# A change to a kernel

A Trainium2 kernel in Tile for eight cores. Each change is traced through the code before it is run; then its result is given, and at the end why.

## The inputs

From the reference program:

~~~python
D_MODEL = 1024
BATCH = 1
SEQ = 1024
DEPTH = 2
D_MIX = D_MODEL
GLA_HEADS = 4
GLA_WIDTH = D_MIX // 2
GLA_DV = GLA_WIDTH // GLA_HEADS
GLA_DK = GLA_DV // 2
GLA_LOWRANK = 16
GLA_TAU = 16.0
GLA_CHUNK = 64
DIL_HEADS = 4
DIL_WIDTH = D_MIX - GLA_WIDTH
DIL_HD = DIL_WIDTH // DIL_HEADS
DIL_PATTERNS = ((128, 1), (512, 4), (2048, 16))
ROPE_THETA = 10000.0
EPS = 1e-6
IN_SIZES = (GLA_HEADS * GLA_DK, GLA_HEADS * GLA_DK, GLA_WIDTH, GLA_WIDTH, GLA_LOWRANK,
            DIL_WIDTH, DIL_WIDTH, DIL_WIDTH, DIL_WIDTH)
IN_COLS = sum(IN_SIZES)
kernel_name = "hybrid_gla_dilated_parallel_heads"
_drawn_inputs = setup_float32
def setup_float32(seed: int = 0) -> dict:
    key = jax.random.key(0)
    ks = jax.random.split(key, 14)
    f = jnp.float32
    nrm = lambda k, shape, s: jax.random.normal(k, shape, f) * s
    return {
        "x": nrm(ks[0], (BATCH, SEQ, D_MODEL), 1.0),
        "c": nrm(ks[1], (BATCH, D_MODEL), 1.0),
        "w_ada": nrm(ks[2], (DEPTH, D_MODEL, 3 * D_MODEL), D_MODEL ** -0.5),
        "b_ada": nrm(ks[3], (DEPTH, 3 * D_MODEL), 0.02),
        "g_pre": 1.0 + nrm(ks[4], (DEPTH, D_MODEL), 0.02),
        "w_in": nrm(ks[5], (DEPTH, D_MODEL, IN_COLS), D_MODEL ** -0.5),
        "w_gate_up": nrm(ks[6], (DEPTH, GLA_LOWRANK, GLA_HEADS * GLA_DK), GLA_LOWRANK ** -0.5),
        "b_gate_up": nrm(ks[7], (DEPTH, GLA_HEADS * GLA_DK), 0.1),
        "g_gla": 1.0 + nrm(ks[8], (DEPTH, GLA_WIDTH), 0.02),
        "g_dil": 1.0 + nrm(ks[9], (DEPTH, DIL_WIDTH), 0.02),
        "w_out": nrm(ks[10], (DEPTH, D_MIX, D_MODEL), D_MIX ** -0.5),
        "g_post": 1.0 + nrm(ks[11], (DEPTH, D_MODEL), 0.02),
    }
def setup_float32(seed=0):
    import zlib
    import numpy as np
    out = dict(_drawn_inputs(seed))
    spreads = {}
    factors = {'g_gla': 4.886, 'g_dil': 5.12, 'g_post': 3.809}
    for name, (base, spread) in spreads.items():
        noise = np.random.default_rng([zlib.crc32(name.encode()), seed]).standard_normal(out[name].shape)
        drawn = base * np.exp(spread * noise) if base else spread * noise
        out[name] = __import__('jax').numpy.asarray(drawn.astype(out[name].dtype))
    for name, factor in factors.items():
        out[name] = (out[name] * factor).astype(out[name].dtype)
    return out
def setup_inputs():
    return {k: jnp.asarray(v).astype(jnp.bfloat16) for k, v in setup_float32(0).items()}
~~~

## The kernel

This version passes the check below.

~~~python
import contextlib
import numpy as np
import ml_dtypes
import concourse.bass as bass
from concourse import mybir
from concourse.libnrt import PhysicalAddress
from concourse.replica_groups import get_dma_mask_from_physical, get_hbm_peer, logical_to_physical_core_id
BF = mybir.dt.bfloat16
F32 = mybir.dt.float32
ACT = mybir.ActivationFunctionType
ALU = mybir.AluOpType
AX = mybir.AxisListType
GROUPS = [list(range(8))]
EPS = 1e-6
NEG = -1e30
def input_shard_spec():
    r8 = ("core_a", "core_b", "hbm")
    return {
        "x": (None, r8, None),
        "w_ada": (None, None, r8),
        "b_ada": (None, r8),
    }
def make_tables():
    n = np.arange(128)
    u, tm = n // 64, n % 64
    same = u[:, None] == u[None, :]
    le = tm[:, None] <= tm[None, :]
    tb = (same & le) / 16.0
    te = (same & ~le) / 16.0
    ind = np.stack([(u == 0), (u == 1)], 1) / 16.0
    amask = (same & le).astype(np.float32)
    ident = np.eye(128)
    rot = np.zeros((128, 128))
    for m in range(64):
        rot[m + 64, m] = -1.0
        rot[m, m + 64] = 1.0
    ones = np.ones((128, 128))
    mean = np.full((128, 128), 1.0 / 128.0)
    q = np.arange(128)[:, None]
    k = np.arange(128)[None, :]
    own_add, own_c = [], []
    for dl in (3, 2, 1, 0):
        d = 128 * dl + q - k
        c = ((d >= 0) & (d <= 64)).astype(int) + ((d >= 0) & (d <= 256) & (d % 2 == 0)) + ((d >= 0) & (d % 8 == 0))
        own_add.append(np.where(c > 0, 0.0, NEG))
        own_c.append(c.T.astype(np.float32))
    own_c += [np.ones((128, 128)), np.ones((128, 128))]
    oth = []
    for s in range(2):
        row = []
        for dl in (1, 0):
            dist = 2 * (128 * dl + q - k) + 2 * s - 1
            row.append(np.where((dist >= 0) & (dist <= 128), 0.0, NEG))
        oth.append(np.concatenate(own_add + row, 1))
    cst = np.concatenate([tb, -tb, te, ind, amask, ident, rot, ones, mean] + own_c, 1)
    f = 10000.0 ** (-np.arange(0, 128, 2, dtype=np.float64) / 128.0)
    cs = np.zeros((2, 128, 1024))
    for par in range(2):
        ang = np.concatenate([f, f])[:, None] * (2 * np.arange(512) + par)[None, :]
        cs[par, :, :512] = np.cos(ang)
        cs[par, :, 512:] = np.sin(ang)
    b = ml_dtypes.bfloat16
    return cst.astype(b), np.stack(oth, 0).astype(b), cs.astype(b)
O_TB, O_NB, O_TE, O_IND = 0, 128, 256, 384
O_AM = 386
O_ID = O_AM + 128
O_ROT = O_ID + 128
O_ONE = O_ROT + 128
O_MEAN = O_ONE + 128
O_C = O_MEAN + 128
O_END = O_C + 768
def kernel(tc, ins, outs):
    nc = tc.nc
    x_d, out_d = ins["x"], outs[0]
    cst_np, oth_np, cs_np = make_tables()
    idn_d = nc.inline_tensor(np.eye(128).astype(ml_dtypes.bfloat16), name="idn_tab")
    cst_d = nc.inline_tensor(cst_np, name="cst_tab")
    oth_d = nc.inline_tensor(oth_np, name="oth_tab")
    cs_d = nc.inline_tensor(cs_np, name="cs_tab")
    flag_d = nc.inline_tensor(np.stack([np.zeros((128, 1)), np.ones((128, 1))]).astype(np.float32), name="flag_tab")
    pid = nc.partition_id()
    s_ = pid % 2
    h_ = pid // 2
    half_ = pid // 4
    with contextlib.ExitStack() as es:
        es.enter_context(tc.manual_schedule(engines={mybir.EngineType.PE, mybir.EngineType.SP}))
        es.enter_context(nc.allow_low_precision("bf16 compute"))
        es.enter_context(nc.allow_non_contiguous_dma("small vectors"))
        P1 = es.enter_context(tc.sbuf_pool(name="p1", bufs=1))
        P2 = es.enter_context(tc.sbuf_pool(name="p2", bufs=1))
        P3 = es.enter_context(tc.sbuf_pool(name="p3", bufs=2))
        PB = es.enter_context(tc.psum_pool(name="pb", bufs=2))
        PS = es.enter_context(tc.psum_pool(name="ps", bufs=4))
        def ps(dt=F32):
            return PS.tile([128, 512 if dt == F32 else 1024], dt, name="bank")
        def ps2():
            return PB.tile([128, 1024], F32, name="wide")
        nc.scalar.preload_act_table_set("natural_log_exp_and_others")
        modT = [P1.tile([128, 8, 3], F32, name=f"modT{l}") for l in range(2)]
        hP = [[P1.tile([128, 2, 8, 128], BF, name=f"hP{l}_{i}") for i in range(4)] for l in range(2)]
        stR = [P1.tile([64, 8, 128], BF, name=f"stR{l}") for l in range(2)]
        rg = [P1.tile([128, 8, 128], BF, name=f"rg{l}") for l in range(2)]
        rd = [P1.tile([128, 8, 64], BF, name=f"rd{l}") for l in range(2)]
        kX = [P1.tile([128, 512], BF, name=f"kX{l}") for l in range(2)]
        vX = [P1.tile([128, 4, 128], BF, name=f"vX{l}") for l in range(2)]
        fin = [P1.tile([128, 7, 256], BF, name=f"fin{i}") for i in range(4)]
        for i in range(4):
            nc.gpsimd.memset(fin[i][:].rearrange("p r f -> p (r f)").bitcast(F32), 0.0)
        shared = [t[:] for t in (modT + hP[0] + hP[1] + stR + rg + rd + fin + kX + vX)]
        xb = P1.tile([128, 1024], BF, name="xb")
        vecC = P1.tile([8, 128], BF, name="vecC")
        vecA = P1.tile([22, 128], BF, name="vecA")
        vecB = P1.tile([20, 128], BF, name="vecB")
        idn = P1.tile([128, 128], BF, name="idn")
        wa = [P1.tile([128, 8, 384], BF, name=f"wa{l}", tag="wa") for l in range(2)]
        cst = P1.tile([128, O_END], BF, name="cst")
        csr = P1.tile([128, 1024], BF, name="csr")
        mk = P1.tile([128, 768], BF, name="mk")
        flag = P1.tile([128, 1], F32, name="flag")
        W = [{nm: P1.tile([128, 8, 320 if nm == "G" else 128], BF, name=f"W{nm}{l}") for nm in "GKQzZV"} for l in range(2)]
        wlr = [P1.tile([128, 8, 16], BF, name=f"wlr{l}") for l in range(2)]
        wup = [P1.tile([16, 64], BF, name=f"wup{l}") for l in range(2)]
        bgz = [P1.tile([128, 64], BF, name=f"bgz{l}") for l in range(2)]
        wo = [[P1.tile([128, 4, 1024], BF, name=f"wo{l}_{i}", tag=f"wo{i}") for i in range(2)] for l in range(2)]
        gate_t = [P1.tile([128, 4], BF, name=f"gate_t{l}") for l in range(5)]
        epst = P1.tile([128, 1], F32, name="epst")
        nc.vector.memset(epst[:], EPS)
        warm = P1.tile([128, 512], BF, name="warm")
        nc.vector.memset(warm[:], 0.0)
        zero8 = P1.tile([64, 8], F32, name="zero8")
        nc.vector.memset(zero8[:], 0.0)
        dd = P1.tile([64, 9], F32, name="dd")
        nc.vector.memset(dd[:, 0:1], 1.0)
        kend = P1.tile([128, 4, 2, 64], BF, name="kend")
        nc.gpsimd.memset(kend[:], 0.0)
        dz = P1.tile([64, 64, 8], F32, name="dz")
        nc.gpsimd.memset(dz[:], 0.0)
        for l in range(2):
            nc.vector.memset(bgz[l][:], 0.0)
        SEG = {"q": (0, 64), "k": (256, 64), "v": (512, 128), "z": (1024, 128),
               "K": (2064, 128), "Q": (1552, 128), "V": (2576, 128), "Z": (3088, 128)}
        GOFF = {"q": 0, "k": 64, "v": 192}
        def load_seg(eng, l, names):
            wv = ins["w_in"][l].rearrange("(k p) c -> p k c", p=128)
            for nm in names:
                off, n = SEG[nm]
                dst = W[l]["G"][:, :, GOFF[nm]:GOFF[nm] + n] if nm in GOFF else W[l][nm][:]
                eng.dma_start(out=dst, in_=wv[:, :, bass.ds(h_ * n + off, n)])
        def load_lr(eng, l):
            wv = ins["w_in"][l].rearrange("(k p) c -> p k c", p=128)
            eng.dma_start(out=wlr[l][:], in_=wv[:, :, 1536:1552])
            eng.dma_start(out=wup[l][:], in_=ins["w_gate_up"][l][:, bass.ds(h_ * 64, 64)])
            eng.dma_start(out=bgz[l][0:1, :], in_=ins["b_gate_up"][l:l + 1, bass.ds(h_ * 64, 64)])
        nc.sync.dma_start(out=xb[:], in_=x_d[0])
        nc.scalar.dma_start(out=idn[:], in_=idn_d[:, :])
        nc.scalar.dma_start(out=wa[0][:], in_=ins["w_ada"][0].rearrange("(k p) c -> p k c", p=128))
        nc.sync.dma_start(out=vecC[:], in_=ins["c"][0].rearrange("(k p) -> k p", p=128))
        nc.sync.dma_start(out=vecA[0:16, :], in_=ins["g_pre"].rearrange("l (k p) -> (l k) p", p=128))
        nc.sync.dma_start(out=vecA[16:22, :], in_=ins["b_ada"].rearrange("l (k p) -> (l k) p", p=128))
        load_lr(nc.sync, 0)
        load_seg(nc.sync, 0, "qkv")
        nc.sync.dma_start(out=vecB[0:16, :], in_=ins["g_post"].rearrange("l (k p) -> (l k) p", p=128))
        nc.sync.dma_start(out=vecB[16:18, :], in_=ins["g_gla"][:, bass.ds(h_ * 128, 128)])
        nc.sync.dma_start(out=vecB[18:20, :], in_=ins["g_dil"][:, bass.ds(h_ * 128, 128)])
        def after(dst, src):
            nc.vector.tensor_copy(dst, src)
        def late_loads(src):
            after(W[0]["K"][0:1, 0, 0:4], src)
            load_seg(nc.sync, 0, "K")
            nc.sync.dma_start(out=cst[:, 0:O_C], in_=cst_d[:, 0:O_C])
            load_seg(nc.sync, 0, "Q")
            nc.sync.dma_start(out=csr[:], in_=cs_d[bass.ds(s_, 1), :, :].rearrange("a p n -> p (a n)"))
            nc.sync.dma_start(out=flag[:], in_=flag_d[bass.ds(s_, 1), :, :].rearrange("a p n -> p (a n)"))
            load_seg(nc.sync, 0, "VzZ")
            nc.sync.dma_start(out=mk[:], in_=oth_d[bass.ds(s_, 1), :, :].rearrange("a p n -> p (a n)"))
            nc.sync.dma_start(out=cst[:, O_C:O_END], in_=cst_d[:, O_C:O_END])
            load_wo(0, 0)
        def gate(i, src):
            nc.sync.dma_start(out=gate_t[i][0:src.shape[0], :], in_=src)
        def load_wo(l, hf):
            e = slice(4 * hf, 4 * hf + 4)
            nc.sync.dma_start(out=wo[l][hf][:], in_=ins["w_out"][l].rearrange("(k p) c -> p k c", p=128)[:, e, :])
        ident = idn[:]
        om = P1.tile([128, 256], BF, name="om")
        nc.vector.memset(om[:, 0:128], 1.0)
        nc.vector.memset(om[:, 128:256], 1.0 / 128.0)
        onesm = om[:, 0:128]
        meanm = om[:, 128:256]
        cc = es.enter_context(tc.collective(replica_groups=GROUPS, shared_outs=shared, sems=24))
        sems = list(cc.sems)
        def bcast(dst, src, **kw):
            sem = sems.pop(0)
            inc = cc.remote_dma_broadcast_einops(dst, src, remote_sem=sem, **kw)
            cc.wait_inc(sem, inc, acquire=[dst])
        def to_partner(dst, src):
            sem = sems.pop(0)
            for arm in tc.SwitchCoreId([mybir.EngineType.Pool], n=128):
                peer = get_hbm_peer(arm.pa)
                cc.remote_dma(dst, src, remote_sem=sem, pid=peer.peer_pid, routing_id=peer.peer_routing_id,
                              dma_engine_mask=peer.peer_dma_mask)
            cc.wait_inc(sem, 16, acquire=[dst])
        def rstd_of(ss, n, name):
            t = P2.tile([128, 1], F32, name=name + "_a")
            nc.scalar.activation(t[:], ss, ACT.Ln, scale=1.0 / n, bias=epst[:])
            o = P2.tile([128, 1], F32, name=name + "_b")
            nc.scalar.activation(o[:], t[:], ACT.Exp, scale=-0.5)
            return o
        cT = P1.tile([128, 8], F32, name="cT")
        VT = P1.tile([128, 50], F32, name="VT")
        sc = P1.tile([128, 8], BF, name="c_s")
        def cond_vector():
            pv0 = ps(BF)
            nc.tensor.transpose(pv0[:, 0:8], vecC[:], idn[0:8, 0:8])
            nc.vector.tensor_copy(cT[:], pv0[:, 0:8])
            pv2 = ps(BF)
            nc.tensor.transpose(pv2[:, 0:22], vecA[:], idn[0:22, 0:22])
            e = P1.tile([128, 8], F32, name="c_e")
            nc.scalar.activation(e[:], cT[:], ACT.Exp, scale=-1.0)
            nc.scalar.activation(e[:], e[:], ACT.Ln, bias=1.0)
            r = P1.tile([128, 8], F32, name="c_r")
            nc.scalar.activation(r[:], e[:], ACT.Exp, scale=-1.0)
            nc.vector.tensor_tensor(sc[:], cT[:], r[:], ALU.mult)
            nc.vector.tensor_copy(VT[:, 8:30], pv2[:, 0:22])
        def vec_late():
            pv1 = ps(BF)
            nc.tensor.transpose(pv1[:, 0:20], vecB[:], idn[0:20, 0:20])
            nc.vector.tensor_copy(VT[:, 30:50], pv1[:, 0:20])
        mods = {}
        def mod_mine(l):
            pm = ps()
            for m in range(3):
                for k in range(8):
                    nc.tensor.matmul(pm[:, m:m + 1], wa[l][:, k, m * 128:(m + 1) * 128], sc[:, k:k + 1],
                                     start=(k == 0), stop=(k == 7))
            mm = P1.tile([128, 3], F32, name=f"mod_mine{l}")
            nc.vector.tensor_tensor(mm[:], pm[:, 0:3], VT[:, 24 + 3 * l:27 + 3 * l], ALU.add)
            bcast(modT[l][:], mm[:], repeat="R p f -> S p R f")
        def mod_use(l):
            mt = modT[l][:].rearrange("p a b -> p (a b)")
            gs = P1.tile([128, 8], F32, name=f"gs{l}")
            nc.vector.scalar_tensor_tensor(gs[:], mt[:, 8:16], 1.0, VT[:, 8 + 8 * l:16 + 8 * l], ALU.add, ALU.mult)
            ggc = P1.tile([128, 8], BF, name=f"ggc{l}")
            mods[l] = (mt, gs, ggc)
        def gate_bcast(l):
            ggc = mods[l][2]
            ggb = P1.tile([128, 1024], BF, name=f"ggb{l}", tag="ggb")
            for hf in range(2):
                pg = ps()
                for d in range(4):
                    e = hf * 4 + d
                    nc.tensor.matmul(pg[:, d * 128:(d + 1) * 128], ggc[:, e:e + 1].to_broadcast([128, 128]), ident,
                                     start=True, stop=True)
                nc.scalar.copy(ggb[:, hf * 512:(hf + 1) * 512], pg[:])
            return ggb
        def fold_a(l):
            plr = ps(BF)
            for k in range(8):
                nc.tensor.transpose(plr[0:16, k * 128:(k + 1) * 128], wlr[l][:, k, :], ident)
            lrT = P2.tile([16, 1024], BF, name="lrT")
            nc.vector.tensor_copy(lrT[:], plr[0:16, 0:1024])
            return lrT
        def fold_b(l, lrT):
            pwz = ps()
            for k in range(8):
                nc.tensor.matmul(pwz[:, k * 64:(k + 1) * 64], lrT[:, k * 128:(k + 1) * 128], wup[l][:], start=True, stop=True)
            nc.vector.tensor_copy(W[l]["G"][:, :, 128:192], pwz[:].rearrange("p (k c) -> p k c", k=8))
        def turn(parts):
            pt = [ps(), ps()]
            for k in (0, 4, 1, 5, 2, 6, 3, 7):
                c = slice(k * 128, (k + 1) * 128)
                for n, (xbf, dg) in enumerate(parts):
                    nc.tensor.matmul(pt[k // 4][:, (k % 4) * 128:(k % 4 + 1) * 128], xbf[:, c], dg[:],
                                     start=(n == 0), stop=(n == len(parts) - 1))
            return pt
        def send_h(l, pt):
            mt, gs, _ = mods[l]
            hm = P1.tile([128, 4, 2, 128], BF, name=f"hm{l}", tag="hm")
            for i in range(4):
                nc.scalar.activation(hm[:, i, 0, :], pt[0][:, i * 128:(i + 1) * 128], ACT.Identity,
                                     bias=mt[:, i:i + 1], scale=gs[:, i:i + 1])
                k = i + 4
                nc.vector.tensor_scalar(hm[:, i, 1, :], pt[1][:, i * 128:(i + 1) * 128], gs[:, k:k + 1], mt[:, k:k + 1],
                                        ALU.mult, ALU.add)
                bcast(hP[l][i][:], hm[:, i], repeat="R p k f -> S p k R f")
            return hm
        def keep_busy(n, lh=None):
            pw = ps()
            for _ in range(n):
                nc.tensor.matmul(pw[:], ident if lh is None else lh, warm[:], start=True, stop=True)
        def silu_gate(pz, g, name):
            e = P2.tile([128, 512], F32, name="sg_e", tag="sg_e")
            nc.scalar.activation(e[:], pz[:], ACT.Exp, scale=-1.0)
            nc.scalar.activation(e[:], e[:], ACT.Ln, bias=1.0)
            r = P2.tile([128, 512], BF, name="sg_r")
            nc.scalar.activation(r[:], e[:], ACT.Exp, scale=-1.0)
            zg = P2.tile([128, 512], BF, name=name, tag=name)
            nc.vector.scalar_tensor_tensor(zg[:], pz[:], g, r[:], ALU.mult, ALU.mult)
            return zg
        def layer(l, xt, sxx, last, mid, late, residual, at_state, at_rg, at_rd):
            w = W[l]
            wG = w["G"]
            order = [0, 4, 1, 5, 2, 6, 3, 7]
            def hk(k):
                return hP[l][k % 4][:, k // 4]
            def own(k):
                return hk(k).rearrange("p r (j q) -> p (r j) q", q=2)[:, :, bass.ds(s_, 1)].rearrange("p a q -> p (a q)")
            pg = ps2()
            pgv = pg[:].rearrange("p (t c) -> p t c", t=4)
            gvp = ps()
            pk = ps()
            pq = ps()
            def k_proj(i):
                nc.tensor.matmul(pk[:], w["K"][:, order[i], :], own(order[i]), start=(i == 0), stop=(i == 7))
            def q_proj(i):
                nc.tensor.matmul(pq[:], w["Q"][:, order[i], :], own(order[i]), start=(i == 0), stop=(i == 7))
            for i, k in enumerate(order):
                if l == 1 and i >= 2:
                    k_proj(i - 2)
                    q_proj(i - 2)
                for t in range(4):
                    lh = hk(k)[:, bass.ds(4 * s_ + t, 1), :].rearrange("p a f -> p (a f)")
                    nc.tensor.matmul(pgv[:, t, 0:192], lh, wG[:, k, 0:192], start=(i == 0 and t % 2 == 0), stop=False)
                    nc.tensor.matmul(gvp[:, t * 128:(t + 1) * 128], lh, wG[:, k, 192:320],
                                     start=(i == 0 and t == 0), stop=(i == 7 and t == 3))
            for t in range(4):
                nc.tensor.matmul(pgv[:, t, 128:192], onesm, bgz[l][:], start=False, stop=(t % 2 == 1))
            la_a = P2.tile([128, 4, 64], F32, name="la_a")
            nc.scalar.activation(la_a[:], pgv[:, :, 128:192], ACT.Abs)
            nc.scalar.activation(la_a[:], la_a[:], ACT.Exp, scale=-1.0)
            nc.scalar.activation(la_a[:], la_a[:], ACT.Ln, bias=1.0)
            la = P2.tile([128, 4, 64], BF, name="la")
            nc.vector.scalar_tensor_tensor(la[:], pgv[:, :, 128:192], 0.0, la_a[:], ALU.min, ALU.subtract)
            for i in range(6 if l == 1 else 0, 8):
                k_proj(i)
            kb = P2.tile([128, 512], BF, name="kb")
            nc.scalar.copy(kb[:], pk[:])
            for i in range(6 if l == 1 else 0, 8):
                q_proj(i)
            qb = P2.tile([128, 512], BF, name="qb")
            nc.vector.tensor_copy(qb[:], pq[:])
            def rotate_in(src):
                ra = P3.tile([128, 512], BF, name="ra")
                rc = P3.tile([128, 512], BF, name="rc")
                nc.vector.tensor_tensor(ra[:], src, csr[:, 0:512], ALU.mult)
                nc.vector.tensor_tensor(rc[:], src, csr[:, 512:1024], ALU.mult)
                return ra, rc
            rk0 = rotate_in(kb[:])
            rq = rotate_in(qb[:])
            gv = P2.tile([128, 4, 128], BF, name="gv")
            nc.vector.tensor_copy(gv[:].rearrange("p t c -> p (t c)"), gvp[:])
            nc.vector.tensor_tensor(mods[l][2][:], mods[l][0][:, 16:24], VT[:, 30 + 8 * l:38 + 8 * l], ALU.mult)
            pe = ps2()
            laf = la[:].rearrange("p t c -> p (t c)")
            def decay():
                nc.tensor.matmul(pe[:, 512:768], cst[:, O_TE:O_TE + 128], laf, start=True, stop=True)
                for i, o in enumerate((O_TB, O_NB)):
                    nc.tensor.matmul(pe[:, i * 256:(i + 1) * 256], cst[:, o:o + 128], laf, start=True, stop=True)
                for t in range(4):
                    nc.tensor.matmul(pe[0:64, 768 + 2 * t:770 + 2 * t], la[:, t, :], cst[:, O_IND:O_IND + 2], start=True, stop=True)
            pv_ = ps()
            def v_block(b):
                for i, k in enumerate(order):
                    lh = hk(k)[:, 2 * b:2 * b + 2, :].rearrange("p r (j q) -> p (r j) q", q=2)[:, :, bass.ds(s_, 1)]
                    nc.tensor.matmul(pv_[:, b * 128:(b + 1) * 128], lh.rearrange("p a q -> p (a q)"), w["V"][:, k, :],
                                     start=(i == 0), stop=(i == 7))
            def rotate(rin, name, scale=None):
                ra, rc = rin
                pr = ps()
                nc.tensor.matmul(pr[:], ident, ra[:], start=True, stop=False)
                nc.tensor.matmul(pr[:], cst[:, O_ROT:O_ROT + 128], rc[:], start=False, stop=True)
                o = P2.tile([128, 512], BF, name=name)
                if scale is not None:
                    nc.scalar.mul(o[:], pr[:], scale)
                else:
                    nc.scalar.copy(o[:], pr[:])
                return o
            v_block(0)
            v_block(1)
            decay()
            kO = rotate(rk0, "kO")
            to_partner(kX[l][:], kO[:])
            E = P2.tile([128, 3, 4, 64], F32, name="E")
            nc.scalar.activation(E[:].rearrange("p i t c -> p (i t c)"), pe[:, 0:768], ACT.Exp)
            nc.scalar.activation(dd[:, 1:9], pe[0:64, 768:776], ACT.Exp)
            nc.scalar.activation(dz[:, :, 1:8], pe[0:64, 769:776].unsqueeze(1).to_broadcast([64, 64, 7]), ACT.Exp)
            for u in range(2):
                r = slice(64 * u, 64 * u + 64)
                nc.vector.tensor_tensor(kend[r, :, u, :], pgv[r, :, 64:128], E[r, 2], ALU.mult)
            qke = P2.tile([128, 4, 2, 64], BF, name="qke")
            nc.vector.tensor_tensor(qke[:], pgv[:, :, 0:128].rearrange("p t (i c) -> p t i c", i=2),
                                    E[:, 0:2].rearrange("p i t c -> p t i c"), ALU.mult)
            v_block(2)
            v_block(3)
            qT = rotate(rq, "qT", 128.0 ** -0.5)
            vr = P2.tile([128, 4, 128], BF, name="vr")
            nc.scalar.copy(vr[:].rearrange("p b f -> p (b f)"), pv_[:])
            to_partner(vX[l][:], vr[:])
            pcs = ps2()
            for n in range(8):
                for b in range(2):
                    nc.tensor.matmul(pcs[0:64, b * 512:(b + 1) * 512].rearrange("p (v n) -> p v n", n=8)[:, :, n],
                                     kend[:, n // 2, n % 2, :], gv[:, n // 2, b * 64:(b + 1) * 64], start=True, stop=True)
            ptq = ps(BF)
            for t in range(4):
                nc.tensor.transpose(ptq[:, t * 128:(t + 1) * 128], qke[:, t].rearrange("p i c -> p (i c)"), ident)
            qeT = P2.tile([64, 512], BF, name="qeT")
            nc.scalar.mul(qeT[:], ptq[0:64, 0:512], 0.125)
            keT = P2.tile([64, 512], BF, name="keT")
            nc.scalar.copy(keT[:], ptq[64:128, 0:512])
            Sb = P2.tile([64, 1024], BF, name="Sb")
            for b in range(2):
                c = slice(b * 512, (b + 1) * 512)
                nc.vector.tensor_tensor_scan(Sb[:, c], dz[:].rearrange("p v n -> p (v n)"), pcs[0:64, c], 0.0, ALU.mult, ALU.add)
            Sv = Sb[:].rearrange("p (v n) -> p v n", n=8)
            st = P1.tile([64, 128], BF, name=f"st{l}")
            nc.vector.tensor_copy(st[:], Sv[:, :, 7])
            bcast(stR[l][:], st[:], repeat="R p f -> S p R f")
            at_state()
            D = P2.tile([64, 8], F32, name="D")
            nc.vector.tensor_tensor_scan(D[:], dd[:, 0:8], zero8[:], flag[0:64, :], ALU.mult, ALU.add)
            qdT = P2.tile([64, 8, 64], BF, name="qdT")
            nc.gpsimd.tensor_tensor(qdT[:], qeT[:].rearrange("p (n i) -> p n i", n=8),
                                    D[:].unsqueeze(2).to_broadcast([64, 8, 64]), ALU.mult)
            def intra():
                pA = ps()
                for t in range(4):
                    nc.tensor.matmul(pA[:, t * 128:(t + 1) * 128], keT[:, t * 128:(t + 1) * 128], qeT[:, t * 128:(t + 1) * 128], start=True, stop=True)
                return pA
            def scores(b):
                no, nx = 128 * (b + 1), (256 if b else 128)
                sc_ = ps2()
                q_b = qT[:, b * 128:(b + 1) * 128]
                nc.tensor.matmul(sc_[:, 512 - no:512], q_b, kO[:, 0:no], start=True, stop=True)
                nc.tensor.matmul(sc_[:, 768 - nx:768], q_b, kX[l][:, no - nx:no], start=True, stop=True)
                ms = P3.tile([128, 768], F32, name="ms")
                nm = P3.tile([128, 1], F32, name="nm")
                def cols(t):
                    if b:
                        return t[:, 512 - no:768]
                    return t[:, 256:768].rearrange("p (a c) -> p a c", a=2)[:, :, 128:256]
                nc.vector.tensor_tensor_reduce(cols(ms), cols(sc_), cols(mk), -1.0, 1e30, ALU.add, ALU.min, nm[:])
                pr = P3.tile([128, 768], BF, name="prob", bufs=4)
                po_ = pr[:, 0:no + nx]
                nc.scalar.activation(po_ if b else po_.rearrange("p (a c) -> p a c", a=2), cols(ms), ACT.Exp, scale=-1.0, bias=nm[:])
                return pr
            def weigh(b, pr):
                nch = b + 1 + (2 if b else 1)
                pt = ps(BF)
                for j in range(nch):
                    nc.tensor.transpose(pt[:, j * 128:(j + 1) * 128], pr[:, j * 128:(j + 1) * 128], ident)
                pT = P3.tile([128, 768], BF, name="pT", bufs=4)
                c0 = O_C + 128 * (3 - b)
                nc.vector.tensor_tensor(pT[:, 0:nch * 128], pt[:, 0:nch * 128], cst[:, c0:c0 + nch * 128], ALU.mult)
                return pT
            def pv(b, pT, pOD, c):
                nch = b + 1 + (2 if b else 1)
                for j in range(nch):
                    vt = vr[:, j, :] if j <= b else vX[l][:, b - (nch - 1 - j), :]
                    nc.tensor.matmul(pOD[:, c:c + 128], vt, pT[:, j * 128:(j + 1) * 128], start=(j == 0), stop=(j == nch - 1))
                for j in range(nch):
                    nc.tensor.matmul(pOD[:, 256 + c:384 + c], onesm, pT[:, j * 128:(j + 1) * 128], start=(j == 0), stop=(j == nch - 1))
            pzg = ps()
            for i, k in enumerate(order):
                nc.tensor.matmul(pzg[:], w["z"][:, k, :], hk(k)[:, bass.ds(4 * s_, 4), :], start=(i == 0), stop=(i == 7))
            pr3 = scores(3)
            pr2 = scores(2)
            pA = intra()
            AT = P2.tile([128, 4, 128], BF, name="AT")
            nc.vector.tensor_tensor(AT[:], pA[:].rearrange("p (t i) -> p t i", t=4),
                                    cst[:, O_AM:O_AM + 128].unsqueeze(1).to_broadcast([128, 4, 128]), ALU.mult)
            pzd = ps()
            for i, k in enumerate(order):
                nc.tensor.matmul(pzd[:], w["Z"][:, k, :], own(k), start=(i == 0), stop=(i == 7))
            pT3 = weigh(3, pr3)
            zgG = silu_gate(pzg, VT[:, 46 + l:47 + l], "zgG")
            pr1 = scores(1)
            zgD = silu_gate(pzd, VT[:, 48 + l:49 + l], "zgD")
            po = ps()
            for t in range(4):
                nc.tensor.matmul(po[:, t * 128:(t + 1) * 128], gv[:, t, :], AT[:, t, :], start=(t == 0), stop=False)
            for n in range(1, 8):
                nc.tensor.matmul(po[:, n * 64:(n + 1) * 64], Sv[:, :, n - 1], qeT[:, n * 64:(n + 1) * 64], start=False, stop=False)
            nc.tensor.matmul(po[:], stR[l][:, bass.ds(h_ * 2, 1), :].rearrange("p a f -> p (a f)"),
                             qdT[:].rearrange("p n i -> p (n i)"), start=False, stop=True)
            sq = P2.tile([128, 512], BF, name="sq")
            nc.scalar.activation(sq[:], po[:], ACT.Square)
            oz = P2.tile([128, 512], BF, name="oz")
            nc.vector.tensor_tensor(oz[:], po[:], zgG[:], ALU.mult)
            pT2 = weigh(2, pr2)
            pr0 = scores(0)
            pm = ps()
            nc.tensor.matmul(pm[:], meanm, sq[:], start=True, stop=True)
            rl = P2.tile([128, 512], F32, name="rl", tag="sg_e")
            nc.scalar.activation(rl[:], pm[:], ACT.Ln, bias=epst[:])
            rr = P2.tile([128, 512], BF, name="rr")
            nc.scalar.activation(rr[:], rl[:], ACT.Exp, scale=-0.5)
            yg = P1.tile([128, 2, 512], BF, name=f"yg{l}", tag="yg")
            nc.vector.tensor_tensor(yg[:, 0, :], oz[:], rr[:], ALU.mult)
            nc.vector.tensor_tensor(yg[:, 1, :], oz[:], rr[:], ALU.mult)
            bcast(rg[l][:], yg[:].rearrange("p a (t f) -> p (a t) f", t=4), rearrange="R p S f -> S p R f")
            at_rg()
            pOD1 = ps()
            pv(3, pT3, pOD1, 128)
            pT1 = weigh(1, pr1)
            pv(2, pT2, pOD1, 0)
            pT0 = weigh(0, pr0)
            yd = P1.tile([128, 8, 64], BF, name=f"yd{l}", tag="yd")
            ydf = yd[:].rearrange("p a b -> p (a b)")
            def finish_a(b0, pOD):
                c = slice(b0 * 128, b0 * 128 + 256)
                sqd = P3.tile([128, 2, 256], BF, name="sqd")
                nc.scalar.activation(sqd[:, 0, :], pOD[:, 0:256], ACT.Square)
                nc.scalar.activation(sqd[:, 1, :], pOD[:, 256:512], ACT.Square, scale=EPS ** 0.5)
                ozd = P3.tile([128, 256], BF, name="ozd")
                nc.vector.tensor_tensor(ozd[:], pOD[:, 0:256], zgD[:, c], ALU.mult)
                return sqd, ozd
            def finish_b(b0, fa):
                sqd, ozd = fa
                c = slice(b0 * 128, b0 * 128 + 256)
                pmd = ps()
                nc.tensor.matmul(pmd[:, 0:256], meanm, sqd[:, 0, :], start=True, stop=False)
                nc.tensor.matmul(pmd[:, 0:256], ident, sqd[:, 1, :], start=False, stop=True)
                ed = P3.tile([128, 256], F32, name="ed")
                nc.scalar.activation(ed[:], pmd[:, 0:256], ACT.Ln)
                rzd = P3.tile([128, 256], BF, name="rzd")
                nc.scalar.activation(rzd[:], ed[:], ACT.Exp, scale=-0.5)
                nc.vector.tensor_tensor(ydf[:, c], ozd[:], rzd[:], ALU.mult)
            fa2 = finish_a(2, pOD1)
            pOD0 = ps()
            pv(1, pT1, pOD0, 128)
            pv(0, pT0, pOD0, 0)
            fa0 = finish_a(0, pOD0)
            mid()
            finish_b(2, fa2)
            CG = ((0, 512), (512, 256), (768, 256))
            po2 = []
            def out_gla(e):
                lh = rg[l][:, bass.ds(2 * e + half_, 1), :].rearrange("p a f -> p (a f)")
                for g, (c0, n) in enumerate(CG):
                    nc.tensor.matmul(po2[g][:, 0:n], lh, wo[l][0][:, e, c0:c0 + n], start=(e == 0), stop=False)
            finish_b(0, fa0)
            residual()
            bcast(rd[l][:], yd[:], rearrange="R p S f -> S p R f")
            at_rd()
            ggb = gate_bcast(l)
            late()
            po2 += [ps() for _ in CG]
            for e in range(4):
                out_gla(e)
            yT = P1.tile([128, 4, 128], BF, name=f"yT{l}", tag="yT")
            for h in range(4):
                nc.vector.tensor_copy(yT[:, h, :].rearrange("p (j q) -> p q j", q=2), rd[l][:, 2 * h:2 * h + 2, :])
            for g, (c0, n) in enumerate(CG):
                for h in range(4):
                    nc.tensor.matmul(po2[g][:, 0:n], yT[:, h, :], wo[l][1][:, h, c0:c0 + n], start=False, stop=(h == 3))
            s2 = P2.tile([128, 3], F32, name="s2")
            su = P2.tile([128, 3], F32, name="su")
            sxu = P2.tile([128, 3], F32, name="sxu")
            uu = P2.tile([128, 1024], F32 if last else BF, name=f"uu{l}", tag="uuL" if last else "uu")
            def act_sq(src, n, acc):
                junk = P3.tile([128, 512], BF, name="junk")
                nc.scalar.activation(junk[:, 0:n], src, ACT.Square, accum_out=acc)
            def cross(g):
                c0, n = CG[g]
                junk = P3.tile([128, 512], BF, name="junk")
                nc.vector.scalar_tensor_tensor(junk[:, 0:n], uu[:, c0:c0 + n], 2.0, xt[:, c0:c0 + n], ALU.mult, ALU.mult,
                                               accum_out=sxu[:, g:g + 1])
            def scaled(g):
                c0, n = CG[g]
                nc.vector.tensor_tensor(uu[:, c0:c0 + n], po2[g][:, 0:n], ggb[:, c0:c0 + n], ALU.mult)
            act_sq(po2[0][:], 512, s2[:, 0:1])
            scaled(0)
            if not last:
                act_sq(uu[:, 0:512], 512, su[:, 0:1])
                cross(0)
            b0 = P2.tile([128, 2], F32, name="post_c")
            nc.vector.tensor_scalar(b0[:, 0:1], s2[:, 0:1], 1.0 / 1024.0, EPS, ALU.mult, ALU.add)
            act_sq(po2[1][:, 0:256], 256, s2[:, 1:2])
            scaled(1)
            act_sq(po2[2][:, 0:256], 256, s2[:, 2:3])
            scaled(2)
            nc.vector.scalar_tensor_tensor(b0[:, 1:2], s2[:, 1:2], 1.0 / 1024.0, b0[:, 0:1], ALU.mult, ALU.add)
            t = P2.tile([128, 1], F32, name="post_a")
            nc.scalar.activation(t[:], s2[:, 2:3], ACT.Ln, scale=1.0 / 1024.0, bias=b0[:, 1:2])
            rs = P1.tile([128, 1], F32, name=f"rs{l}")
            nc.scalar.activation(rs[:], t[:], ACT.Exp, scale=-0.5)
            if last:
                return uu, rs
            act_sq(uu[:, 512:1024], 512, su[:, 1:2])
            for g in (1, 2):
                cross(g)
            keep_busy(5)
            t1 = P2.tile([128, 3], F32, name="t1")
            nc.vector.tensor_scalar(t1[:, 0:1], su[:, 1:2], su[:, 0:1], rs[:], ALU.add, ALU.mult)
            nc.vector.tensor_scalar(t1[:, 1:2], sxu[:, 1:2], sxu[:, 0:1], sxu[:, 2:3], ALU.add, ALU.add)
            nc.vector.tensor_scalar(t1[:, 2:3], t1[:, 0:1], t1[:, 1:2], rs[:], ALU.add, ALU.mult)
            keep_busy(6, uu[:, 512:640])
            t2 = P2.tile([128, 1], F32, name="pre_a")
            nc.scalar.activation(t2[:], t1[:, 2:3], ACT.Ln, scale=1.0 / 1024.0, bias=sxx)
            rs2 = P2.tile([128, 1], F32, name="pre_b")
            nc.scalar.activation(rs2[:], t2[:], ACT.Exp, scale=-0.5)
            dgx = P2.tile([128, 128], BF, name="dg")
            nc.vector.tensor_scalar(dgx[:], ident, rs2[:], None, ALU.mult)
            dgu = P2.tile([128, 128], BF, name="dgu")
            nc.vector.tensor_scalar(dgu[:], ident, rs2[:], rs[:], ALU.mult, ALU.mult)
            mod_use(l + 1)
            send_h(l + 1, turn([(xb, dgx), (uu, dgu)]))
            keep_busy(6)
            return uu, rs
        ss0 = P1.tile([128, 2], F32, name="ss0")
        junk0 = P2.tile([128, 1024], BF, name="junk0", tag="xn")
        nc.scalar.activation(junk0[:, 0:512], xb[:, 0:512], ACT.Square, accum_out=ss0[:, 0:1])
        nc.vector.scalar_tensor_tensor(junk0[:, 512:1024], xb[:, 512:1024], 1.0, xb[:, 512:1024], ALU.mult, ALU.mult,
                                       accum_out=ss0[:, 1:2])
        ss1 = P1.tile([128, 1], F32, name="ss1")
        nc.vector.tensor_tensor(ss1[:], ss0[:, 0:1], ss0[:, 1:2], ALU.add)
        with tc.manual_schedule(engines={mybir.EngineType.DVE, mybir.EngineType.PE, mybir.EngineType.SP}):
            rs0 = rstd_of(ss1[:], 1024.0, "pre")
            sxx = P1.tile([128, 1], F32, name="sxx")
            nc.vector.tensor_scalar(sxx[:], ss1[:], 1.0 / 1024.0, EPS, ALU.mult, ALU.add)
            dg0 = P2.tile([128, 128], BF, name="dg")
            nc.vector.tensor_scalar(dg0[:], ident, rs0[:], None, ALU.mult)
            cond_vector()
            pt0 = turn([(xb, dg0)])
            mod_mine(0)
            mod_use(0)
            hm = send_h(0, pt0)
            late_loads(hm[0:1, 3, 1, 0:4])
            lr0 = fold_a(0)
            fold_b(0, lr0)
            vec_late()
        keep_busy(3)
        def loads_1():
            gate(0, stR[0][:, 7, 0:4])
            load_wo(0, 1)
            nc.sync.dma_start(out=wa[1][:], in_=ins["w_ada"][1].rearrange("(k p) c -> p k c", p=128))
            load_lr(nc.sync, 1)
            load_seg(nc.sync, 1, "qkK")
        def loads_2():
            gate(1, rg[0][:, 7, 0:4])
            load_seg(nc.sync, 1, "v")
        def loads_3():
            gate(2, rd[0][:, 7, 0:4])
            load_seg(nc.sync, 1, "QVzZ")
        def loads_4():
            gate(3, hP[1][3][:, 1, 7, 0:4])
            load_wo(1, 0)
        def loads_5():
            gate(4, stR[1][:, 7, 0:4])
            load_wo(1, 1)
        def mid0():
            mod_mine(1)
        def late0():
            fold_b(1, fold_a(1))
        uu0, rs_0 = layer(0, xb, sxx[:], False, mid0, late0, lambda: None, loads_1, loads_2, loads_3)
        loads_4()
        x1 = P1.tile([128, 1024], F32, name="x1")
        def residual():
            nc.gpsimd.tensor_tensor(x1[:], uu0[:], rs_0[:].to_broadcast([128, 1024]), ALU.mult)
            nc.gpsimd.tensor_tensor(x1[:], x1[:], xb[:], ALU.add)
        uu1, rs_1 = layer(1, x1, None, True, lambda: None, lambda: None, residual, loads_5, lambda: None, lambda: None)
        xn = P2.tile([128, 1024], BF, name="xn", tag="xn")
        for hf in range(4):
            cs = slice(hf * 256, (hf + 1) * 256)
            nc.vector.scalar_tensor_tensor(xn[:, cs], uu1[:, cs], rs_1[:], x1[:, cs], ALU.mult, ALU.add)
        fsem = [sems.pop(0) for _ in range(4)]
        for arm in tc.SwitchCoreId([mybir.EngineType.Pool], n=128):
            base = arm.logical - arm.logical % 8
            root = PhysicalAddress.from_phys(logical_to_physical_core_id(base, 0), node_id=0)
            if arm.logical == base:
                for hf in range(4):
                    total = 0
                    for r in range(1, 8):
                        src = logical_to_physical_core_id(base + r, 0)
                        total += bin(get_dma_mask_from_physical(src, root.phys)).count("1")
                    cc.wait_inc(fsem[hf], total, acquire=[fin[hf][:]])
            else:
                for hf in range(4):
                    cc.remote_dma(fin[hf][:, arm.logical - base - 1, :], xn[:, hf * 256:(hf + 1) * 256],
                                  remote_sem=fsem[hf], pid=root.pnc, routing_id=root.rid,
                                  dma_engine_mask=get_dma_mask_from_physical(arm.pa.phys, root.phys))
        nc.sync.dma_start(out=out_d[0, 0:128, :], in_=xn[:])
        ov = out_d[0, 128:1024, :].rearrange("(r p) d -> p r d", p=128)
        for hf in range(4):
            eng = nc.sync if hf % 2 == 0 else nc.scalar
            eng.dma_start(out=ov[:, :, hf * 256:(hf + 1) * 256], in_=fin[hf][:])
~~~

## The check

Each version is built for the chip and then run in the instruction-level simulator with its race detector on. The run must end, and the outputs must be finite and agree with the reference within bounds. A version can fail by a data race, a semaphore race, a deadlock, NaN or inf, wrong values, a read of memory that it has not written, or a refusal by the build. The simulator fills memory that was never written with NaN and refuses most reads of bytes that still belong to an earlier tile. Tile gives a tile its slot at its first write; tiles of one tag take their slots in the order in which the code first writes them, while other ready work may be reordered; a deadlock over slots is found when the kernel is built.

## Change 1, to the kernel above

~~~diff
--- before.py
+++ after.py
@@ -265,28 +265,27 @@
                 nc.tensor.matmul(pwz[:, k * 64:(k + 1) * 64], lrT[:, k * 128:(k + 1) * 128], wup[l][:], start=True, stop=True)
             nc.vector.tensor_copy(W[l]["G"][:, :, 128:192], pwz[:].rearrange("p (k c) -> p k c", k=8))
         def turn(parts):
-            pt = [ps(), ps()]
+            t0, t4, t1, t5, wa_, wd = ps(), ps(), ps(), ps(), ps2(), ps2()
+            at = {0: t0[:, 0:128], 4: t4[:, 0:128], 1: t1[:, 0:128], 5: t5[:, 0:128], 2: wa_[:, 0:128], 3: wa_[:, 512:640],
+                  6: wd[:, 0:128], 7: wd[:, 512:640]}
             for k in (0, 4, 1, 5, 2, 6, 3, 7):
                 c = slice(k * 128, (k + 1) * 128)
                 for n, (xbf, dg) in enumerate(parts):
-                    nc.tensor.matmul(pt[k // 4][:, (k % 4) * 128:(k % 4 + 1) * 128], xbf[:, c], dg[:],
-                                     start=(n == 0), stop=(n == len(parts) - 1))
-            return pt
-        def send_h(l, pt):
+                    nc.tensor.matmul(at[k], xbf[:, c], dg[:], start=(n == 0), stop=(n == len(parts) - 1))
+            return at
+        def send_h(l, at):
             mt, gs, _ = mods[l]
             hm = P1.tile([128, 4, 2, 128], BF, name=f"hm{l}", tag="hm")
             for i in range(4):
-                nc.scalar.activation(hm[:, i, 0, :], pt[0][:, i * 128:(i + 1) * 128], ACT.Identity,
-                                     bias=mt[:, i:i + 1], scale=gs[:, i:i + 1])
+                nc.scalar.activation(hm[:, i, 0, :], at[i], ACT.Identity, bias=mt[:, i:i + 1], scale=gs[:, i:i + 1])
                 k = i + 4
-                nc.vector.tensor_scalar(hm[:, i, 1, :], pt[1][:, i * 128:(i + 1) * 128], gs[:, k:k + 1], mt[:, k:k + 1],
-                                        ALU.mult, ALU.add)
+                nc.vector.tensor_scalar(hm[:, i, 1, :], at[k], gs[:, k:k + 1], mt[:, k:k + 1], ALU.mult, ALU.add)
                 bcast(hP[l][i][:], hm[:, i], repeat="R p k f -> S p k R f")
             return hm
         def keep_busy(n, lh=None):
-            pw = ps()
+            pw = ps2()
             for _ in range(n):
-                nc.tensor.matmul(pw[:], ident if lh is None else lh, warm[:], start=True, stop=True)
+                nc.tensor.matmul(pw[:, 0:512], ident if lh is None else lh, warm[:], start=True, stop=True)
         def silu_gate(pz, g, name):
             e = P2.tile([128, 512], F32, name="sg_e", tag="sg_e")
             nc.scalar.activation(e[:], pz[:], ACT.Exp, scale=-1.0)
@@ -532,18 +531,20 @@
             fa0 = finish_a(0, pOD0)
             mid()
             finish_b(2, fa2)
-            CG = ((0, 512), (512, 256), (768, 256))
+            CG = ((0, 256), (256, 256), (512, 256), (768, 256))
             po2 = []
             def out_gla(e):
                 lh = rg[l][:, bass.ds(2 * e + half_, 1), :].rearrange("p a f -> p (a f)")
                 for g, (c0, n) in enumerate(CG):
                     nc.tensor.matmul(po2[g][:, 0:n], lh, wo[l][0][:, e, c0:c0 + n], start=(e == 0), stop=False)
             finish_b(0, fa0)
-            residual()
+            residual(gv[0:1, 0, 0:4])
             bcast(rd[l][:], yd[:], rearrange="R p S f -> S p R f")
             at_rd()
             ggb = gate_bcast(l)
             late()
+            if not last:
+                mod_use(l + 1)
             po2 += [ps() for _ in CG]
             for e in range(4):
                 out_gla(e)
@@ -553,57 +554,64 @@
             for g, (c0, n) in enumerate(CG):
                 for h in range(4):
                     nc.tensor.matmul(po2[g][:, 0:n], yT[:, h, :], wo[l][1][:, h, c0:c0 + n], start=False, stop=(h == 3))
-            s2 = P2.tile([128, 3], F32, name="s2")
-            su = P2.tile([128, 3], F32, name="su")
-            sxu = P2.tile([128, 3], F32, name="sxu")
-            uu = P2.tile([128, 1024], F32 if last else BF, name=f"uu{l}", tag="uuL" if last else "uu")
-            def act_sq(src, n, acc):
-                junk = P3.tile([128, 512], BF, name="junk")
-                nc.scalar.activation(junk[:, 0:n], src, ACT.Square, accum_out=acc)
+            s2 = P2.tile([128, 4], F32, name="s2")
+            su = P2.tile([128, 4], F32, name="su")
+            sxu = P2.tile([128, 4], F32, name="sxu")
+            sm = P2.tile([128, 8], F32, name="sm")
+            uu = P2.tile([128, 1024], F32 if last else BF, name=f"uu{l}")
+            def act_sq(src, acc):
+                junk = P3.tile([128, 256], BF, name="junka")
+                nc.scalar.activation(junk[:], src, ACT.Square, scale=1.0 / 32.0, accum_out=acc)
             def cross(g):
                 c0, n = CG[g]
-                junk = P3.tile([128, 512], BF, name="junk")
-                nc.vector.scalar_tensor_tensor(junk[:, 0:n], uu[:, c0:c0 + n], 2.0, xt[:, c0:c0 + n], ALU.mult, ALU.mult,
+                junk = P3.tile([128, 256], BF, name="junkd")
+                nc.vector.scalar_tensor_tensor(junk[:], uu[:, c0:c0 + n], 2.0 / 1024.0, xt[:, c0:c0 + n], ALU.mult, ALU.mult,
                                                accum_out=sxu[:, g:g + 1])
             def scaled(g):
                 c0, n = CG[g]
+                act_sq(po2[g][:, 0:n], s2[:, g:g + 1])
                 nc.vector.tensor_tensor(uu[:, c0:c0 + n], po2[g][:, 0:n], ggb[:, c0:c0 + n], ALU.mult)
-            act_sq(po2[0][:], 512, s2[:, 0:1])
-            scaled(0)
-            if not last:
-                act_sq(uu[:, 0:512], 512, su[:, 0:1])
-                cross(0)
-            b0 = P2.tile([128, 2], F32, name="post_c")
-            nc.vector.tensor_scalar(b0[:, 0:1], s2[:, 0:1], 1.0 / 1024.0, EPS, ALU.mult, ALU.add)
-            act_sq(po2[1][:, 0:256], 256, s2[:, 1:2])
-            scaled(1)
-            act_sq(po2[2][:, 0:256], 256, s2[:, 2:3])
-            scaled(2)
-            nc.vector.scalar_tensor_tensor(b0[:, 1:2], s2[:, 1:2], 1.0 / 1024.0, b0[:, 0:1], ALU.mult, ALU.add)
-            t = P2.tile([128, 1], F32, name="post_a")
-            nc.scalar.activation(t[:], s2[:, 2:3], ACT.Ln, scale=1.0 / 1024.0, bias=b0[:, 1:2])
-            rs = P1.tile([128, 1], F32, name=f"rs{l}")
-            nc.scalar.activation(rs[:], t[:], ACT.Exp, scale=-0.5)
+            def add3(o, v):
+                nc.vector.tensor_scalar(o, v[:, 0:1], v[:, 1:2], v[:, 2:3], ALU.add, ALU.add)
+            for g in range(4):
+                scaled(g)
+                if g == 2:
+                    add3(sm[:, 0:1], s2)
+                    nc.vector.tensor_scalar(sm[:, 1:2], sm[:, 0:1], EPS, None, ALU.add)
+                if g and not last:
+                    if g == 3:
+                        t = P2.tile([128, 1], F32, name="post_a")
+                        nc.scalar.activation(t[:], s2[:, 3:4], ACT.Ln, bias=sm[:, 1:2])
+                        rs = P1.tile([128, 1], F32, name=f"rs{l}")
+                        nc.scalar.activation(rs[:], t[:], ACT.Exp, scale=-0.5)
+                    c0, n = CG[g - 1]
+                    act_sq(uu[:, c0:c0 + n], su[:, g - 1:g])
+                    cross(g - 1)
             if last:
+                t = P2.tile([128, 1], F32, name="post_a")
+                nc.scalar.activation(t[:], s2[:, 3:4], ACT.Ln, bias=sm[:, 1:2])
+                rs = P1.tile([128, 1], F32, name=f"rs{l}")
+                nc.scalar.activation(rs[:], t[:], ACT.Exp, scale=-0.5)
                 return uu, rs
-            act_sq(uu[:, 512:1024], 512, su[:, 1:2])
-            for g in (1, 2):
-                cross(g)
-            keep_busy(5)
-            t1 = P2.tile([128, 3], F32, name="t1")
-            nc.vector.tensor_scalar(t1[:, 0:1], su[:, 1:2], su[:, 0:1], rs[:], ALU.add, ALU.mult)
-            nc.vector.tensor_scalar(t1[:, 1:2], sxu[:, 1:2], sxu[:, 0:1], sxu[:, 2:3], ALU.add, ALU.add)
-            nc.vector.tensor_scalar(t1[:, 2:3], t1[:, 0:1], t1[:, 1:2], rs[:], ALU.add, ALU.mult)
-            keep_busy(6, uu[:, 512:640])
+            act_sq(uu[:, 768:1024], su[:, 3:4])
+            cross(3)
+            keep_busy(3)
+            add3(sm[:, 2:3], su)
+            add3(sm[:, 3:4], sxu)
+            idr = P2.tile([128, 128], BF, name="idr")
+            nc.vector.tensor_scalar(idr[:], ident, rs[:], None, ALU.mult)
+            nc.vector.tensor_scalar(sm[:, 5:6], sxu[:, 3:4], sm[:, 3:4], None, ALU.add)
+            nc.vector.tensor_scalar(sm[:, 4:5], su[:, 3:4], sm[:, 2:3], rs[:], ALU.add, ALU.mult)
+            nc.vector.tensor_tensor(sm[:, 6:7], sm[:, 4:5], sm[:, 5:6], ALU.add)
+            keep_busy(4, uu[:, 768:896])
             t2 = P2.tile([128, 1], F32, name="pre_a")
-            nc.scalar.activation(t2[:], t1[:, 2:3], ACT.Ln, scale=1.0 / 1024.0, bias=sxx)
+            nc.scalar.activation(t2[:], sm[:, 6:7], ACT.Ln, scale=rs[:], bias=sxx)
             rs2 = P2.tile([128, 1], F32, name="pre_b")
             nc.scalar.activation(rs2[:], t2[:], ACT.Exp, scale=-0.5)
             dgx = P2.tile([128, 128], BF, name="dg")
             nc.vector.tensor_scalar(dgx[:], ident, rs2[:], None, ALU.mult)
             dgu = P2.tile([128, 128], BF, name="dgu")
-            nc.vector.tensor_scalar(dgu[:], ident, rs2[:], rs[:], ALU.mult, ALU.mult)
-            mod_use(l + 1)
+            nc.scalar.activation(dgu[:], idr[:], ACT.Copy, scale=rs2[:])
             send_h(l + 1, turn([(xb, dgx), (uu, dgu)]))
             keep_busy(6)
             return uu, rs
@@ -652,10 +660,11 @@
             mod_mine(1)
         def late0():
             fold_b(1, fold_a(1))
-        uu0, rs_0 = layer(0, xb, sxx[:], False, mid0, late0, lambda: None, loads_1, loads_2, loads_3)
+        uu0, rs_0 = layer(0, xb, sxx[:], False, mid0, late0, lambda src: None, loads_1, loads_2, loads_3)
         loads_4()
         x1 = P1.tile([128, 1024], F32, name="x1")
-        def residual():
+        def residual(src):
+            after(x1[0:1, 0:4], src)
             nc.gpsimd.tensor_tensor(x1[:], uu0[:], rs_0[:].to_broadcast([128, 1024]), ALU.mult)
             nc.gpsimd.tensor_tensor(x1[:], x1[:], xb[:], ALU.add)
         uu1, rs_1 = layer(1, x1, None, True, lambda: None, lambda: None, residual, loads_5, lambda: None, lambda: None)
~~~

### Trace

1. The diff, hunk by hunk.
 - `turn`: two `ps()` tiles become four `ps()` tiles (`t0`, `t4`, `t1`, `t5`) and two `ps2()` tiles (`wa_`, `wd`), and a dict `at` maps k to a 128-column slice.
 - `send_h`: reads `at[i]` and `at[k]` in place of `pt[0]`, `pt[1]`.
 - `keep_busy`: its tile moves from `ps()` to `ps2()`, columns 0:512.
 - `CG`: four groups of 256, so `po2` is four `ps()` tiles.
 - `residual(gv[0:1, 0, 0:4])` gets an argument, and `mod_use(l + 1)` moves ahead of the `po2` tiles.
 - Statistics: `s2`, `su`, `sxu` get four columns; `sm`, `idr`, `junka`, `junkd` are new; `uu` loses its explicit tag.
 - `dgu` moves to a ScalarE Copy.
 - Driver: `residual(src)` first calls `after(x1[0:1, 0:4], src)`.

2. PSUM budget. `PS` has `bufs=4`, each tile 2048 bytes per partition, one bank. `PB` has `bufs=2`, each `[128, 1024]` F32, two banks. The total is 4 + 4 = 8 banks, the whole 16 KiB per partition. All `ps()` tiles carry the name "bank" and share four slots; all `ps2()` tiles carry "wide" and share two. Change 1 alters no pool size.

3. Banks inside `turn`. k = 0, 4, 1, 5 each have a bank of their own. k = 2 and 3 use `wa_[:, 0:128]` and `wa_[:, 512:640]`: 512 F32 columns are 2048 bytes, so k = 3 is in the second bank. `wd` holds 6 and 7 likewise. With two parts, the group for k opens and closes before the next k, so no open group is cleared by another's start. Each reader now has a bank without a different k in it. No bank conflict arises here.

4. Are the slots in `turn` free when the prologue calls it? The prologue runs `cond_vector()`, then `pt0 = turn([(xb, dg0)])`, then `mod_mine(0)`, `mod_use(0)` and `hm = send_h(0, pt0)`. `cond_vector` takes two "bank" tiles, `pv0` and `pv2`. They are read by `nc.vector.tensor_copy(cT[:], pv0[:, 0:8])` and `nc.vector.tensor_copy(VT[:, 8:30], pv2[:, 0:22])`, neither of which depends on `turn`. So both free up. `t0` and `t4` take the other two slots, `t1` and `t5` the two released ones. `wa_` and `wd` take both "wide" slots. `turn` itself completes.

5. What does `mod_mine(0)` need? Its first line is `pm = ps()`, and its first write is `nc.tensor.matmul(pm[:, m:m + 1], ...)` with m = 0, k = 0. That is the seventh "bank" tile in code order: `pv0`, `pv2`, `t0`, `t4`, `t1`, `t5`, `pm`. With four slots, `pm` must reuse a slot from one of `t0`, `t4`, `t1`, `t5`.

6. When is one of those four released? Only after its last reader. The only readers are in `send_h`: `at[0]` by `nc.scalar.activation(hm[:, i, 0, :], at[i], ..., bias=mt[:, i:i + 1], scale=gs[:, i:i + 1])` and `at[4]` by the `tensor_scalar` with `gs[:, k:k + 1], mt[:, k:k + 1]`; i = 1 reads `at[1]` and `at[5]`. For all four, `mt` and `gs` are operands.

7. Where do `mt` and `gs` come from? `mod_use(0)` makes `mt` a view of `modT[0]` and computes `gs` from `mt[:, 8:16]`. `modT[0]` is filled by `bcast(modT[l][:], mm[:], ...)`, whose `cc.wait_inc(sem, inc, acquire=[dst])` guards its readers. `mm` is written by `tensor_tensor(mm[:], pm[:, 0:3], ...)`. So release of `t0` waits for `modT[0]`, which waits for `mm`, which waits for `pm`, which waits for a slot held by `t0`, `t4`, `t1` or `t5`. The chain closes on itself.

8. Could a reordering break the cycle? PE is under `tc.manual_schedule`, both in the outer context and in the inner one, so its 8 matmuls of `turn` stay ahead of the 24 of `mod_mine(0)`. Tiles of one tag are also first written in code order, so `pm` cannot take a slot before `t1` and `t5`. The broadcast waits on other cores do not help, since every core runs the same prologue and none can send `mm`.

9. Resolving this against the earlier form: it held `pt = [ps(), ps()]`, two of four slots, so `pm` took a third. That margin of two is what the four single-bank tiles use up. The two "wide" tiles do not matter to the cycle, since `pm` uses "bank".

10. Remaining places: layer end. `po2` takes all four "bank" slots after the `gate_bcast` and fold tiles are read. `keep_busy(3)` and `keep_busy(4, ...)` now take "wide", so they need no slot of `po2`. `turn` for layer 1 takes four "bank" slots, released as `act_sq` and the `uu` product read each `po2[g]`; those do not wait on `turn`. No "bank" tile sits between `turn` and `send_h` there, and `mod_use(l + 1)` depends only on `mod_mine(1)` from `mid()`. This place closes.

11. Statistics. `act_sq` with `scale=1.0 / 32.0` squares to 1/1024. `add3` at g = 2 reads columns 0 to 2, all written by `scaled(0)` to `scaled(2)`; column 3 joins as the Ln input, with EPS in `sm[:, 1:2]`. For the second norm, `sm[:, 6:7]` is su·rs + sxu, and `scale=rs[:]` gives su·rs² + sxu·rs, to which `sxx` is added. That agrees with the former `t1` chain. Columns `sm[:, 0:7]` read are each written first. `idr` times `rs2` equals the former product up to bf16 rounding.

12. `x1` and `uu`. `after(x1[0:1, 0:4], src)` writes a DVE copy of `gv` that the following full GpSimd write overwrites; both touch the tile `x1`, so Tile orders them. `uu0` and `uu1` had distinct tags before and still have distinct names. SBUF growth is `idr` at 256 bytes plus tens of bytes; the two junk tags total what `junk` did.

13. Weighing. The only fault found is the slot cycle of steps 5 to 8, which involves no timing: it holds on every core and every schedule, and precedes all the layer code. Slot deadlocks are found when the kernel is built. The forecast is a deadlock over the "bank" slots, with `pm` of `mod_mine(0)` waiting for `t0`.

Verdict before the run: it deadlocks (chance of passing: 3 in 100).

### Result

The version deadlocked.

~~~text
concourse.bass_interp.DeadlockException: Deadlock detected!
Tile bank_265 (needed by I-266, InstMatmult from kernel.py::233) is waiting for a slot of tag 'bank' (without tag= or offset=, a tile's tag is its name) of pool 'ps' (bufs=4); all of that tag's slots are held by bank_251, bank_252, bank_253, bank_254.
If the tiles on a line above must be live at the same time, raise bufs= for their tag or give some of them another tag.
Core 0, ins I-267, InstMatmult from kernel.py::233 deadlocked waiting for instruction I-266, InstMatmult from kernel.py::233 to start in instruction I-267
Core 0, ins I-268, InstMatmult from kernel.py::233 deadlocked waiting for instruction I-267, InstMatmult from kernel.py::233 to start in instruction I-268
Core 0, ins I-275, InstMatmult from kernel.py::233 deadlocked waiting for instruction I-273, InstMatmult from kernels/tile_own_9
~~~

## Trying a fix

Steps 5 to 8 found it: bank_265 is `pm` of `mod_mine(0)`, wanted by I-266 at line 233; bank_251 to bank_254 are `t0`, `t4`, `t1`, `t5`. The message's last line is cut. `pm` must be taken and released before `turn`.

~~~diff
--- before.py
+++ after.py
@@ -630,6 +630,6 @@
             nc.vector.tensor_scalar(dg0[:], ident, rs0[:], None, ALU.mult)
             cond_vector()
+            mod_mine(0)
             pt0 = turn([(xb, dg0)])
-            mod_mine(0)
             mod_use(0)
             hm = send_h(0, pt0)
~~~

`pm` now follows only `pv0` and `pv2`, and `mm` releases it without any tile of `turn`; four bank slots then serve `turn`, and `send_h` finds `modT[0]` on its way. Layer 0's end already calls `mod_use` ahead of `turn`. By count SBUF reaches about 212,768 of about 212,800 bytes with `idr`, which is tight. The ScalarE Copy with a tensor scale and the rounding of `idr` are the other risks, all smaller than the odds of passing. Chance of passing: 87 in 100.

The patched version passed the check.

The pass shows that taking and releasing `pm` before `turn` cures the cycle; the patched version was not run on a chip. All of `turn`'s tiles stay. The patch gives up an overlap: PE is ordered manually, so the prologue's `turn`, which needs only `xb` and `dg0`, now follows matmuls that need `wa[0]` and `sc`. Letting two slices of `turn` share a "bank" tile would leave `pm` a slot and keep the overlap, so the words "must be taken and released before `turn`" in the try are too strong. The pass does not confirm the forecast's SBUF byte count.

## Why change 1 failed

A tile's slot returns only after its last reader, and tiles of one tag are first written in code order. So a helper may leave every slot of a tag filled only if at least one of those tiles has readers that no later tile of that tag feeds. The order of first writes is the slot rule given with the check. Before the change, the two `ps()` tiles of `turn` left two of the four "bank" slots, so `pm` found one.

On a chip. The build stops while the instructions are being ordered, so no program exists and nothing reaches a chip.

The trace in hindsight. The trace's forecast was right. Steps 5 to 7 decided it, and step 8 showed that no reordering opens the cycle.

Two side remarks need mending. Step 10 says `mod_use(l + 1)` "depends only on `mod_mine(1)`"; it also reads `VT[:, 8 + 8 * l:16 + 8 * l]`, columns 16 to 23 for layer 1, which `cond_vector` writes with `VT[:, 8:30]`. That write comes in the prologue, so the step's conclusion stands. Step 12 puts the SBUF growth at 256 bytes "plus tens of bytes". SBUF tiles are padded to 32 bytes per partition, so the fourth columns of `s2`, `su` and `sxu` add nothing. `sm` adds 32 bytes, while the removed `post_c` and `t1` give back 64. The growth is therefore 224 bytes, less than the step says.

The failing build stopped before the layer-end questions could be tested. The patched version keeps those lines unchanged, with the four own banks of `turn`, so its pass speaks for the conclusions of steps 10 to 12, the byte count aside, though it tests no hunk alone.

To carry over. When a change gives a helper more tiles of one tag, count the tiles still unread at each call site. Where they fill every slot, check whether a later tile of that tag is needed, directly or through a chain of other work, to produce an operand of those tiles' readers.
